# A change to a kernel

A Trainium2 kernel in Tile. Each change is traced through the code before it is run; then its result is given, and at the end why.

## The inputs

From the reference program:

~~~python
D_MODEL = 1024
BATCH = 1
SEQ = 256
DEPTH = 2
DEC_BATCH = 1
DEC_SEQ = 1024
PAST_LEN = 128
N_MIXERS = 2
N_GLA = (DEPTH + 1) // 2
N_SG = DEPTH // 2
GLA_HEADS = 4
GLA_DK = D_MODEL // 2
GLA_DV = D_MODEL
GLA_HK = GLA_DK // GLA_HEADS
GLA_HV = GLA_DV // GLA_HEADS
GLA_RANK = 16
GLA_TAU = 16.0
GLA_CHUNK = 64
SG_CHUNK = 128
SG_GROUPS = 4
SG_WIDTH = D_MODEL
SG_GD = SG_WIDTH // SG_GROUPS
FFN_HIDDEN = -(-8 * D_MODEL // 768) * 256
EPS = 1e-6
kernel_name = 'hybrid_gla_sgu_adaln_encoder'
_first_inputs = setup_inputs
_narrow_inputs = setup_inputs
~~~

The reference program's inputs, by name, type and shape:

~~~text
x_prompt: float32 [1, 256, 1024]
x_sample: float32 [1, 1024, 1024]
c_prompt: float32 [1, 1024]
c_sample: float32 [1, 1024]
norm_g: float32 [2, 4, 1024]
w_ada: float32 [2, 1024, 6144]
b_ada: float32 [2, 6144]
gla_w_in: float32 [1, 1024, 3072]
gla_w_gk1: float32 [1, 2, 1024, 16]
gla_w_gk2: float32 [1, 2, 16, 512]
gla_b_gk: float32 [1, 2, 512]
gla_g_head: float32 [1, 256]
gla_w_out: float32 [1, 1024, 1024]
sg_w_in: float32 [1, 1024, 2048]
sg_b_in: float32 [1, 2048]
sg_ln_g: float32 [1, 1024]
sg_ln_b: float32 [1, 1024]
sg_w_s: float32 [1, 4, 128, 128]
sg_b_s: float32 [1, 4, 128]
sg_w_out: float32 [1, 1024, 1024]
ffn_w_in: float32 [2, 1024, 5632]
ffn_w_out: float32 [2, 2816, 1024]
~~~

## The kernel

This version passes the check below. Parts that the changes do not touch are left out, as marked.

~~~python
from contextlib import ExitStack
import concourse.bass as bass
import concourse.tile as tile
from concourse import mybir
from concourse._compat import with_exitstack
from concourse.masks import make_identity
F32 = mybir.dt.float32
F32R = mybir.dt.float32r
U32 = mybir.dt.uint32
AF = mybir.ActivationFunctionType
ALU = mybir.AluOpType
PSUM = bass.MemoryType.PSUM
DRAM = bass.MemoryType.DRAM
D = 1024
KD = 8
NP = 256
NS = 1024
HID = 2816
NH = HID // 128
HEADS = 4
EPS = 1e-6
GELU_A = 0.7978845608028654
GELU_B = 0.044715 * GELU_A
BLK = {"A": 512, "B": 512, "C": 256}
COND = {"A": 0, "B": 0, "C": 1}
ORDER = ["C", "A", "B"]
# ... lines 27 to 32 stand in the diff
    tc: tile.TileContext,
    x_prompt, x_sample, c_prompt, c_sample, norm_g, w_ada, b_ada,
    gla_w_in, gla_w_gk1, gla_w_gk2, gla_b_gk, gla_g_head, gla_w_out,
    sg_w_in, sg_b_in, sg_ln_g, sg_ln_b, sg_w_s, sg_b_s, sg_w_out,
    ffn_w_in, ffn_w_out, y_prompt, y_sample,
):
    nc = tc.nc
    pe, act, dve, pool, dma = nc.tensor, nc.scalar, nc.vector, nc.gpsimd, nc.sync.dma_start
    const = ctx.enter_context(tc.tile_pool(name="const", bufs=1))
    hp = ctx.enter_context(tc.tile_pool(name="hp", bufs=1))
    rawp = ctx.enter_context(tc.tile_pool(name="rawp", bufs=3))
    up = ctx.enter_context(tc.tile_pool(name="up", bufs=DRING))
    psp = ctx.enter_context(tc.tile_pool(name="psp", bufs=1, space=PSUM))
    drp = ctx.enter_context(tc.tile_pool(name="drp", bufs=1, space=DRAM))
    uid = [0]
    def nm(s):
        uid[0] += 1
        return f"{s}_{uid[0]}"
    def ps_mm(wide=True):
        ps_mm.i += 1
        if wide and ps_mm.i % 5 >= 2:
            return ps_so()
        return psp.tile([128, 512], F32, tag="mm", bufs=2, name=nm("pmm"))
    ps_mm.i = 0
    def ps_ax():
        return psp.tile([128, 512], F32, tag="ax", bufs=3, name=nm("pax"))
    def ps_so():
        return psp.tile([128, 512], F32, tag="so", bufs=3, name=nm("pso"))
    ident = const.tile([128, 128], F32)
    make_identity(nc, ident)
    ones_d = const.tile([128, 128], F32)
    pool.memset(ones_d, 1.0 / D)
    eps_t = const.tile([128, 1], F32)
    pool.memset(eps_t, EPS)
    vec1 = const.tile([128, 98], F32)
    vec2 = const.tile([128, 96], F32)
    mods = [const.tile([128, 6, 2, 8], F32, name=nm("mods")) for _ in range(2)]
    sct = const.tile([128, 2, 8], F32)
    V_NG, V_GK, V_SGB, V_GH, V_C = 0, 64, 72, 80, 82
    hhi = {b: hp.tile([128, KD, n], F32R, name=nm("hhi" + b)) for b, n in BLK.items()}
    hlo = {b: hp.tile([128, KD, n], F32R, name=nm("hlo" + b)) for b, n in BLK.items()}
# ... lines 74 to 102 stand in the diff
        def next(self, key, ahead=2):
            self.ahead(1)
            k, hi, lo = self.ready.pop(0)
            assert k == key, (k, key)
            self.ahead(ahead)
            return hi, lo
    units = Units()
    class Work:
        def __init__(self):
            self.q = []
            self.credit = 0.0
        def push(self, gen):
            self.q.append(gen)
            return gen
        def tick(self, us):
            self.credit += us
            while self.q and self.credit > 0:
                try:
                    self.credit -= next(self.q[0])
                except StopIteration:
                    self.q.pop(0)
            if not self.q:
                self.credit = 0.0
        def drain(self, gen=None):
            while self.q and (gen is None or gen in self.q):
                g = self.q.pop(0)
                for _ in g:
                    pass
                if g is gen:
                    break
            self.credit = 0.0
    vec = Work()
    fill = Work()
    def drain_with(gen, other):
        while gen in vec.q:
            vec.tick(1.0)
            if other is not None:
                next(other, None)
    def tick(us, rate=0.7):
        vec.tick(us * rate)
        fill.tick(us)
    def cols(w, m, width=128, k0=0, kn=KD):
# ... lines 145 to 153 stand in the diff
        spec_cols(("k", h), W_in, 512 + h * 128)
        for i in range(2):
            spec_half(("v", h, i), W_in, 1024 + h * 256, i)
        for i in range(2):
            spec_cols(("r", h, i), W_in, 2048 + h * 256 + i * 128)
    def spec_out(tag, w):
# ... lines 160 to 178 stand in the diff
    spec_ffn(1)
    def mm3(ps, w, blk, ks=range(KD)):
        hi, lo = w
        for k in ks:
            c = slice(k * 128, (k + 1) * 128)
            pe.matmul(ps, lhsT=hi[:, c], rhs=hhi[blk][:, k, :], start=(k == 0), stop=False)
            pe.matmul(ps, lhsT=hi[:, c], rhs=hlo[blk][:, k, :], start=False, stop=False)
            pe.matmul(ps, lhsT=lo[:, c], rhs=hhi[blk][:, k, :], start=False, stop=(k == KD - 1))
    def mm3_tok(ps, w2, blk, t0):
        i = 0
        for k in range(KD):
            whi, wlo = w2[k // 4]
            c = slice((k % 4) * 256, (k % 4 + 1) * 256)
            t = slice(t0, t0 + 128)
            for l, r in (
                (hhi[blk][:, k, t], whi[:, c]),
                (hlo[blk][:, k, t], whi[:, c]),
                (hhi[blk][:, k, t], wlo[:, c]),
            ):
                pe.matmul(ps, lhsT=l, rhs=r, start=(i == 0), stop=(i == 3 * KD - 1))
                i += 1
    def ada_group(L, g, wp, tag, nb, ahead=0, half=None):
        ps = ps_ax()
        pieces = [(k, hf) for k in range(KD) for hf in ((0,) if half is not None else (0, 1))]
        raws = []
        def load(i):
            k, hf = pieces[i]
            raw = wp.tile([128, 1024], F32, tag=tag, bufs=nb, name=nm("wada"))
            w = w_ada[L, k * 128 : (k + 1) * 128, g * 2048 : (g + 1) * 2048]
            if half is None:
                dma(out=raw, in_=w[:, hf * 1024 : (hf + 1) * 1024])
            else:
                dma(out=raw.rearrange("p (a c) -> p a c", a=2), in_=w.rearrange("p (a h c) -> p a h c", a=2, h=2)[:, :, half, :])
            raws.append(raw)
        for i, (k, hf) in enumerate(pieces):
# ... lines 214 to 216 left out
            raw = raws[i]
# ... lines 218 to 235 left out
        md = mods[L]
        nh = nq // 2
        fs = slice(0, 8) if half is None else slice(4 * half, 4 * half + 4)
        for vv in range(2):
# ... lines 240 to 255 left out
    def act_set(name, after):
        with tc.issue_after(after.ins):
            act.preload_act_table_set(name)
    def log_exp_set(after):
        act_set("natural_log_exp_and_others", after)
    def sq_add(acc, a, k, p):
        n = a.shape[-1]
        if k == 0:
            act.activation(acc, a, AF.Square)
        else:
            sq = p.tile([128, n], F32, tag="sq", name=nm("sq"))
            act.activation(sq, a, AF.Square)
            dve.tensor_add(acc, acc, sq)
    def rstd_of(acc, n, p, ones=ones_d, exp=False):
# ... lines 270 to 285 left out
    def col(md, v, cd, k):
        return md[:, v, cd, k : k + 1]
    last_hi = [None]
    def apply_norm(blk, L, first, xt, r, keep=None, ks=range(KD)):
        n, cd, f = BLK[blk], COND[blk], BLK[blk] / 512
        md = mods[L]
        vsh, vsc = (0, 1) if first else (3, 4)
        last = None
        for k in ks:
            sh = col(md, vsh, cd, k)
# ... lines 296 to 302 left out
            last = (k, u, sh)
# ... lines 304 to 309 left out
    def post_norm(blk, L, first, y, acc, xs, xd, p, acc2=None, pre=None):
        n, cd, f = BLK[blk], COND[blk], BLK[blk] / 512
        md = mods[L]
        vg = 2 if first else 5
        kn = 512 // n
# ... lines 315 to 320 left out
        for k in range(KD):
            if k % kn == 0:
                xk = pre.pop(0)
# ... lines 324 to 337 left out
    def load_piece(p, src, blk, i):
        n = BLK[blk]
        kn = 512 // n
        t = p.tile([128, kn, n], F32, tag="xk", bufs=3, name=nm("xk"))
        dma(out=t, in_=src[blk][:, i * kn : (i + 1) * kn, :])
        return t
    def split_h(blk, k, a):
        act.copy(hhi[blk][:, k, :], a)
        dve.tensor_sub(hlo[blk][:, k, :], a, hhi[blk][:, k, :].bitcast(F32))
    def old_heads(blk, ld, hs=range(6)):
        kn = 512 // BLK[blk]
# ... lines 349 to 358 left out
    gl1 = tc.tile_pool(name="gl1", bufs=1, reuse_waits="tile")
# ... lines 360 to 364 left out
    def vproj(blk, wv, rate=1.0):
        nt = BLK[blk] // 128
        v = (g1p if blk != "B" else glp[0]).tile([128, nt, 256], F32, tag="v" + blk, name=nm("v"))
# ... lines 368 to 374 left out
    with tc.tile_pool(name="st", bufs=1, reuse_waits="tile") as st:
# ... lines 376 to 378 left out
        dma(out=rows1[V_C : V_C + 8, :], in_=c_sample.rearrange("a (k p) -> (a k) p", p=128))
        dma(out=rows1[V_C + 8 : V_C + 16, :], in_=c_prompt.rearrange("a (k p) -> (a k) p", p=128))
        dma(out=rows1[V_NG : V_NG + 64, :], in_=ngr)
        dma(out=rows1[V_GK : V_GK + 8, :], in_=gla_b_gk[0].rearrange("e (h p) -> (e h) p", p=128))
        dma(out=rows1[V_SGB : V_SGB + 8, :], in_=sg_b_in[0, 0:1024].rearrange("(k p) -> k p", p=128))
        dma(out=rows1[V_GH : V_GH + 2, :], in_=gla_g_head[0].rearrange("(k p) -> k p", p=128))
        dma(out=rows2, in_=b_ada.rearrange("l (k p) -> (l k) p", p=128))
# ... lines 386 to 393 left out
        src = {"A": (x_sample[0], 0), "B": (x_sample[0], 512), "C": (x_prompt[0], 0)}
# ... lines 395 to 397 left out
        def load_x(blk, tiles=None, bank=ps_mm):
# ... lines 399 to 404 left out
                a = rawp.tile([128, D], F32, tag="raw", name=nm("xtok"))
# ... lines 406 to 411 left out
                    (act.copy if hf or blk == "B" else dve.tensor_copy)(
                        t[:, 4 * hf : 4 * hf + 4, i * 128 : (i + 1) * 128], ps.rearrange("p (j t) -> p j t", j=4)
                    )
        class STP:
            def tile(self, shape, dt, tag, name):
                return st.tile(shape, dt, tag=tag, bufs=3 if tag == "r" else 2, name=name)
        stp = STP()
        accs = {}
        def norm_b():
            n = BLK["B"]
            acc = st.tile([128, n], F32, tag="accB", bufs=1, name=nm("acc"))
# ... lines 423 to 430 left out
            accs[blk] = st.tile([128, BLK[blk]], F32, tag="acc" + blk, bufs=1, name=nm("acc"))
# ... lines 432 to 435 left out
            def tile(self, shape, dt, tag, bufs, name):
                self.i += 1
                return up.tile(shape, dt, tag=("uhi", "ulo")[self.i % 2], name=name)
# ... lines 439 to 445 left out
        g1hi = up.tile([128, 1024], F32R, tag="uhi", name=nm("g1hi"))
        raw = rawp.tile([128, 1024], F32, tag="raw", name=nm("raw"))
# ... lines 448 to 466 left out
        def gk1(ps, blk, ks=range(KD)):
# ... lines 468 to 472 left out
            tmp = stp.tile([128, BLK[blk]], F32, tag="sq", name=nm("g1t"))
# ... lines 474 to 483 left out
        def qk(blk, wq, wk, rate=0.7):
            n = BLK[blk]
            us_ = 5.2 * n / 512
# ... lines 487 to 493 left out
        def products(i, blk, n=0):
# ... lines 495 to 530 left out
        vec.drain(gen_b)
        ps = ps_mm(False)
# ... lines 533 to 536 left out
    with tc.tile_pool(name="gl", bufs=1, reuse_waits="tile") as gl:
        glp[0] = gl
        NTQ = 6
# ... lines 540 to 550 left out
        raw = rawp.tile([128, 1024], F32, tag="raw", name=nm("raw"))
# ... lines 552 to 555 left out
        for e in range(2):
            hi, lo = w2[e]
            b0 = 64 * e
# ... lines 559 to 562 left out
        def tq(n):
            return gl.tile([128, n], F32, tag="tq", bufs=NTQ, name=nm("tq"))
        def prep(h, e, blk, out):
            n = BLK[blk]
            f = n / 512
            nt, nch = n // 128, n // 64
# ... lines 569 to 574 left out
            t1, t2 = tq(n), tq(n)
# ... lines 576 to 584 left out
            if e == 0:
                dve.tensor_tensor_scan(t1, rm, t2, 0.0, ALU.mult, ALU.add)
                last = v1[:, :, 63:64]
            else:
                dve.tensor_tensor_scan(t1[:, ::-1], rm, t2[:, ::-1], 0.0, ALU.mult, ALU.add)
                last = v1[:, :, 0:1]
# ... lines 591 to 604 left out
            t3 = lambda a: a.rearrange("p (t c) -> p t c", c=128)
            t4 = lambda a: a.rearrange("p (t c j) -> p t c j", c=2, j=64)
# ... lines 607 to 613 left out
            j0, j1 = (128, 0) if e == 0 else (0, 1)
# ... lines 615 to 622 left out
        def step(h, e, blk, pr):
            n = BLK[blk]
            nt = n // 128
# ... lines 626 to 628 left out
            tiles = list(range(nt)) if e == 0 else list(range(nt))[::-1]
# ... lines 630 to 643 left out
            for i in range(nt):
                for j in range(2):
                    c0 = i * 128 + j * 64
# ... lines 647 to 650 left out
            pb = pbuf[blk]
# ... lines 652 to 660 left out
            for j, i in enumerate(tiles):
                S = state[e]
                c0 = i * 128
                first = seq_first and j == 0
                last = seq_last and j == nt - 1
# ... lines 666 to 694 left out
            def tile(self, shape, dt, tag, name):
                return tq(shape[1])
        tqp = TQP()
        r_done = set()
        def rproj(h, pairs):
            ws = {}
            for d, blk in pairs:
# ... lines 702 to 705 left out
                hi, lo = ws[d]
# ... lines 707 to 717 left out
        def head_norm(blk):
# ... lines 719 to 721 left out
            acc = tq(n)
# ... lines 723 to 730 left out
        def head_gate(h, blk):
# ... lines 732 to 734 left out
            gs = []
# ... lines 736 to 752 left out
        def old_load(blk):
            kn = 512 // BLK[blk]
# ... lines 755 to 760 left out
        RATES = (
# ... lines 762 to 764 left out
        for h in range(HEADS):
            if h > 0:
# ... lines 767 to 769 left out
                vec.drain()
# ... lines 771 to 775 left out
            wv = [units.next(("v", h, i), 2 - i) for i in range(2)] if h else wv0
# ... lines 777 to 780 left out
            vec.drain()
            fill.drain()
            pairs = [(d, b) for b in ORDER for d in range(2)] if h == 3 else [(d, b) for d in range(2) for b in ORDER]
            fill.push(rproj(h, pairs))
            for i, (e, blk) in enumerate(STEPS):
# ... lines 786 to 788 left out
                rate = RATES[h == 3][e][blk]
                for y, us_ in enumerate(step(h, e, blk, preps.pop(0))):
# ... lines 791 to 795 left out
                    if e == 0:
                        vec.tick(1.8 if h < 3 or blk != "A" else 1.0)
                for _ in nxt_prep:
                    pass
                if h == 3:
                    if e == 0:
                        vec.push(head_norm(blk))
                        vec.push(head_gate(h, blk))
                    if i >= 2 and i != 4:
                        ob = {2: "C", 3: "A", 5: "B"}[i]
                        while (3, ob) not in r_done:
                            fill.tick(1.0)
                        if ob != "B":
                            vec.push(old_heads(ob, old_load(ob)))
                elif e == 0:
                    vec.push(head_norm(blk))
            fill.drain()
            if h == 3:
                units.ahead(4)
                break
            for blk in ORDER:
                vec.push(head_gate(h, blk))
        vec.drain()
    gl1.__exit__(None, None, None)
# ... lines 820 to 829 stand in the diff
            ys = {b: ytile(b) for b in blks}
            acc = {b: acc_tile(b) for b in blks}
            if p == 0:
                order = [(m, "C") for m in range(4)] + [(m, "A") for m in range(4)]
                order += [(m, b) for m in range(4, 8) for b in blks]
            else:
                order = [(m, "B") for m in range(8)]
            w = {}
            for m, b in order:
                if m not in w:
                    w[m] = units.next((tag, p, m), 1 if p == 0 and m < 4 else 2)
                ps = ps_mm()[:, : BLK[b]]
                mm3(ps, w[m], b)
                act.copy(ys[b][:, m, :], ps)
                sq_add(acc[b], ys[b][:, m, :], m, bt)
                tick(5.2 * BLK[b] / 512, 1.0 if p else 0.9)
            if p == 0:
# ... lines 847 to 852 stand in the diff
                    vec.push(gens[b])
        return gens
    def boundary(blk, L, first, y, acc, xs, xd):
        if xd is None:
            yield from post_norm(blk, L, first, y, acc, xs, xd, bt)
            return
        acc2 = acc_tile(blk)
        yield from post_norm(blk, L, first, y, acc, xs, xd, bt, acc2)
        yield 1.5
# ... lines 862 to 946 stand in the diff
    def ffn0_done(blk, y, acc):
        nxt[blk] = boundary(blk, 0, False, y, acc, x_dr[1], x_dr[2])
# ... lines 949 to 955 stand in the diff
            dma(out=t, in_=src_row.partition_broadcast(128))
            return t
        bv = bc_row(sg_b_in[0, 1024:2048], 1024)
        lng = bc_row(sg_ln_g[0], 1024)
        bsb = sg.tile([128, 4, 128], F32)
        dma(out=bsb.rearrange("p g t -> p (g t)"), in_=sg_b_s[0].rearrange("g t -> (g t)").partition_broadcast(128))
        wst = sg.tile([128, 4, 128], F32)
        eps4 = sg.tile([128, 1], F32)
        pool.memset(eps4, 4.0 * EPS)
        def gelu2(x, out):
            w = x.shape[-1]
            t = bt.tile([128, w], F32, tag="sq", name=nm("ge"))
            with tc.issue_after(last_hi[0].ins):
                act.activation(t, x, AF.Square, scale=GELU_B**0.5)
            dve.scalar_tensor_tensor(out=t, in0=t, scalar=GELU_A, in1=x, op0=ALU.add, op1=ALU.mult)
# ... lines 971 to 989 stand in the diff
            v = vv[blk]
            nt = BLK[blk] // 128
            if half == 0:
                bns[blk] = sg.tile([128, nt, 2, 6], F32, tag="bn" + blk, bufs=1, name=nm("bn"))
            for i in range(nt):
                a = v[:, i, half * 512 : (half + 1) * 512]
                gelu2(a, a)
                yield 1.3
                dve.bn_stats(bns[blk][:, i, half, :], a)
                yield 0.6
        def ln_stats(blk):
            nt = BLK[blk] // 128
            mv = sg.tile([128, nt, 2], F32, tag="mv" + blk, bufs=1, name=nm("mv"))
            for i in range(nt):
                dve.bn_aggr(mv[:, i, :], bns[blk][:, i, :, :])
            rs = sg.tile([128, nt, 1], F32, tag="rs" + blk, bufs=1, name=nm("rs"))
            tt = sg.tile([128, nt, 1], F32, tag="tt", bufs=2, name=nm("tt"))
# ... lines 1007 to 1009 left out
            dve.scalar_tensor_tensor(out=tt, in0=var, scalar=eps4, in1=tt, op0=ALU.add, op1=ALU.mult)
            dve.tensor_scalar(tt, tt, -0.5, 1.5, ALU.mult, ALU.add)
# ... lines 1012 to 1014 left out
        def ln_apply(blk, half, lnb):
            v = vv[blk]
            mv, rs = mvs[blk]
            c = slice(half * 512, (half + 1) * 512)
            for i in range(BLK[blk] // 128):
                dve.scalar_tensor_tensor(out=v[:, i, c], in0=v[:, i, c], scalar=mv[:, i, 0:1], in1=lng[:, c], op0=ALU.subtract, op1=ALU.mult)
                dve.scalar_tensor_tensor(out=v[:, i, c], in0=v[:, i, c], scalar=rs[:, i, :], in1=lnb[:, c], op0=ALU.mult, op1=ALU.add)
                yield 1.3
        us = {}
        def u_pre(m, blk, w):
            n = BLK[blk]
            ps = ps_mm()[:, :n]
            mm3(ps, w, blk)
            u = sg.tile([128, n], F32, tag="u" + blk, bufs=2, name=nm("u"))
            act.activation(u, ps, AF.Identity, bias=vec1[:, V_SGB + m : V_SGB + m + 1])
            us[m, blk] = u
        def u_gelu(m):
            for blk in ORDER:
                gelu2(us[m, blk], us[m, blk])
                yield 1.3 * BLK[blk] / 512
        raw = rawp.tile([128, 1024], F32, tag="raw", name=nm("raw"))
        dma(out=raw[:, 0:512].rearrange("p (g s) -> p g s", g=4), in_=sg_w_s[0].rearrange("g t s -> t g s"))
        pw = ps_ax()
        for g in range(4):
# ... lines 1039 to 1045 stand in the diff
            if ada is not None:
                fill.push(ada)
                fill.push(ada_group(1, 2, rawp, "raw", 3))
            if blk == "A":
# ... lines 1050 to 1066 stand in the diff
        for half in range(2):
            for blk in ORDER:
                vec.push(ln_apply(blk, half, lnb))
        def u_proj(m, blk, w):
            u_pre(m, blk, w)
            u = us[m, blk]
            gelu2(u, u)
            tick(5.2 * BLK[blk] / 512, 0.7)
        def spatial(m, blk, spill=True):
            n = BLK[blk]
            nt = n // 128
            g = m // 2
            ps = ps_ax()[:, :n]
            for i in range(nt):
                pe.matmul(ps[:, i * 128 : (i + 1) * 128], lhsT=vv[blk][:, i, m * 128 : (m + 1) * 128], rhs=wst[:, g, :], start=True, stop=True)
            t = bt.tile([128, n], F32, tag="t", name=nm("sp"))
            dve.tensor_add(
                t.rearrange("p (t c) -> p t c", c=128), ps.rearrange("p (t c) -> p t c", c=128),
                bsb[:, g, :].unsqueeze(1).to_broadcast([128, nt, 128]),
            )
            u = us[m, blk]
# ... lines 1088 to 1090 left out
        def reload(blk):
            n = BLK[blk]
            kn = 512 // n
# ... lines 1094 to 1107 left out
        for m in range(1, 6):
            w = units.next(("su", m))
            if m == 1:
# ... lines 1111 to 1113 left out
                while len(vec.q) > 3:
                    vec.drain(vec.q[0])
# ... lines 1116 to 1119 left out
            if m == 2:
                vec.drain(vec.q[0]) if len(vec.q) > 3 else None
            if m == 5:
                vec.drain()
            for blk in ORDER:
                spatial(m - 1, blk)
        for blk in ORDER:
            spatial(5, blk)
        w67 = [units.next(("su", m)) for m in (6, 7)]
        for blk in ORDER:
# ... lines 1130 to 1133 left out
        vec.drain()
        fill.drain()
    gens = out_proj("so", 1, x_dr[2], x_dr[3])
    units.ahead(3)
    with tc.tile_pool(name="f1", bufs=1, reuse_waits="tile") as fp:
        dst = {"A": (y_sample[0], 0), "B": (y_sample[0], 512), "C": (y_prompt[0], 0)}
        def emit(blk, y, i, ot, hf):
            ps = ps_mm()
            for j in range(4):
                pe.transpose(ps[:, j * 128 : (j + 1) * 128], y[:, hf * 4 + j, i * 128 : (i + 1) * 128], ident)
            act.copy(ot[:, hf * 512 : (hf + 1) * 512], ps)
        def rows_out(blk, y):
            d, o = dst[blk]
            for i in range(BLK[blk] // 128):
                ot = rawp.tile([128, D], F32, tag="raw", name=nm("ot"))
                for hf in range(2):
                    emit(blk, y, i, ot, hf)
                    yield 0.7
                dma(out=d[o + i * 128 : o + (i + 1) * 128, :], in_=ot)
        def rows_c():
            ts = []
            for hf in range(2):
                t = rawp.tile([128, 4, 256], F32, tag="raw", name=nm("xc"))
# ... lines 1157 to 1163 stand in the diff
                    for j in range(4):
                        pe.transpose(ps[:, j * 128 : (j + 1) * 128], ts[hf][:, j, i * 128 : (i + 1) * 128], ident)
                    act.copy(ots[i][:, hf * 512 : (hf + 1) * 512], ps)
                    yield 0.6
            fin["ots"] = ots
        def rows_y(y, tiles, ks):
            for k in ks:
                for i, ps in enumerate(tiles):
                    pe.transpose(ps[:, (k % 4) * 128 : (k % 4 + 1) * 128], y[:, k, i * 128 : (i + 1) * 128], ident)
        def ffn1_each(blk, m, y):
            if blk != "C":
                return
            act.activation(y[:, m, :], y[:, m, :], AF.Copy, scale=col(mods[1], 5, 1, m))
            if m == 6:
                vec.drain(fin["rows_c"])
                fin["t0"] = [ps_ax() for _ in range(2)]
                rows_y(y, fin["t0"], range(4))
        def finish_c(y, acc):
            d, o = dst["C"]
            ots = fin["ots"]
            t1 = [ps_mm() for _ in range(2)]
            rows_y(y, t1, range(4, 7))
            ms = ps_ax()[:, 0:2]
            for i in range(2):
                pe.matmul(ms[:, i : i + 1], lhsT=acc[:, i * 128 : (i + 1) * 128], rhs=ones_d[:, 0:1], start=True, stop=True)
            rows_y(y, t1, [7])
            r = newton(ms, 2, fp)
            for hf, ts in enumerate((fin["t0"], t1)):
                for i, ps in enumerate(ts):
                    c = slice(hf * 512, (hf + 1) * 512)
                    dve.scalar_tensor_tensor(out=ots[i][:, c], in0=ps, scalar=r[:, i : i + 1], in1=ots[i][:, c], op0=ALU.mult, op1=ALU.add)
                    dma(out=d[o + i * 128 : o + (i + 1) * 128, c], in_=ots[i][:, c])
        fin = {}
        def ffn1_done(blk, y, acc):
            fin[blk] = y
            if blk == "C":
                vec.drain()
                finish_c(y, acc)
                return
            vec.push(post_norm(blk, 1, False, y, acc, x_dr[3], None, bt))
# ... lines 1204 to 1210 stand in the diff
    "x_prompt", "x_sample", "c_prompt", "c_sample", "norm_g", "w_ada", "b_ada",
    "gla_w_in", "gla_w_gk1", "gla_w_gk2", "gla_b_gk", "gla_g_head", "gla_w_out",
    "sg_w_in", "sg_b_in", "sg_ln_g", "sg_ln_b", "sg_w_s", "sg_b_s", "sg_w_out",
    "ffn_w_in", "ffn_w_out",
]
_OUTS = [((1, 256, 1024), "float32"), ((1, 1024, 1024), "float32")]
def kernel(**inputs):
    import numpy as _np
    import concourse.bacc as _bacc
    import concourse.tile as _tile
# ... lines 1221 to 1224 left out
    for name in _INS:
        a = _np.ascontiguousarray(inputs[name])
        arrays[f"in_{name}_dram"] = a
        args.append(nc.dram_tensor(f"in_{name}_dram", a.shape, _mybir.dt.from_np(a.dtype), kind="ExternalInput").ap())
    for i, (shape, dtype) in enumerate(_OUTS):
        dt = _mybir.dt.from_np(_np.dtype(dtype))
        args.append(nc.dram_tensor(f"out_{i}_dram", shape, dt, kind="ExternalOutput").ap())
# ... lines 1232 to 1235 left out
~~~

## The check

Each version is built for the chip and then run in the instruction-level simulator with its race detector on. The run must end, and the outputs must be finite and agree with the reference within bounds. A version can fail by a data race, a semaphore race, a deadlock, NaN or inf, wrong values, a read of memory that it has not written, or a refusal by the build. The simulator fills memory that was never written with NaN and refuses most reads of bytes that still belong to an earlier tile. Tile gives a tile its slot at its first write; tiles of one tag take their slots in the order in which the code first writes them, while other ready work may be reordered; a deadlock over slots is found when the kernel is built.

## Change 1, to the kernel above

~~~diff
--- before.py
+++ after.py
@@ -27,6 +27,7 @@
 DRING = 5
 END_RATE = 1.05
 VR = 1.2
+NPL = 2
 @with_exitstack
 def encoder_kernel(
     ctx: ExitStack,
@@ -74,29 +75,58 @@
     x_dr = [{b: drp.tile([128, KD, n], F32, name=nm("xdr" + b)) for b, n in BLK.items()} for _ in range(4)]
     r_dr = [{b: drp.tile([128, 2, n], F32, name=nm("rdr" + b)) for b, n in BLK.items()} for _ in range(2)]
     og_dr = [{b: drp.tile([128, KD, n], F32, name=nm("ogdr" + b)) for b, n in BLK.items()} for _ in range(2)]
+    g_dr = [{b: drp.tile([128, NH, n], F32, name=nm("gdr" + b)) for b, n in BLK.items()} for _ in range(2)]
     class Units:
         def __init__(self):
             self.specs = []
             self.ready = []
             self.pos = 0
-            self.extra = None
-        def load(self):
-            key, src, shape, extra = self.specs[self.pos]
-            self.pos += 1
+            self.n = 0
+            self.spare = None
+            self.pair = None
+        def raw(self, src, shape):
             raw = rawp.tile([128, 1024], F32, tag="raw", name=nm("raw"))
             if shape is None:
                 dma(out=raw, in_=src)
             else:
-                dma(out=raw.rearrange("p (a b) -> p a b", b=shape), in_=src)
-            if extra:
-                hi = self.extra.tile([128, 1024], F32R, tag="xhi", name=nm("xhi"))
-                lo = self.extra.tile([128, 1024], F32R, tag="xlo", name=nm("xlo"))
+                a, b = src.shape[1], src.shape[2]
+                dma(out=raw[:, : a * b].rearrange("p (a b) -> p a b", b=b), in_=src)
+            return raw
+        def parts(self, raw):
+            self.n += 1
+            if self.spare is not None and self.n % 6 == 0:
+                both = self.spare()
+                hi, lo = both[:, 0, :], both[:, 1, :]
             else:
                 hi = up.tile([128, 1024], F32R, tag="uhi", name=nm("uhi"))
                 lo = up.tile([128, 1024], F32R, tag="ulo", name=nm("ulo"))
             act.copy(hi, raw)
             dve.tensor_sub(lo, raw, hi.bitcast(F32))
-            self.ready.append((key, hi, lo))
+            return hi, lo
+        def load(self):
+            key, src, shape = self.specs[self.pos]
+            self.pos += 1
+            if key[0] == "ua":
+                self.pair = [self.raw(x, 128) for x in src]
+                w = self.pair[0]
+            elif key[0] == "us":
+                w = self.sums()
+            elif key[0] == "ub":
+                w = self.pair[1]
+            elif key[0] == "ut":
+                w = self.sum[:, 2:4, :].rearrange("p s c -> p (s c)")
+            else:
+                w = self.raw(src, shape)
+            self.ready.append((key, *self.parts(w)))
+        def sums(self):
+            a, b = self.pair
+            s = self.sum = self.sum_tile()
+            a1, a2, b1, b2 = a[:, 0:512], a[:, 512:1024], b[:, 0:512], b[:, 512:1024]
+            dve.tensor_add(s[:, 0, :], b1, b2)
+            dve.tensor_sub(s[:, 1, :], s[:, 0, :], a1)
+            dve.tensor_sub(s[:, 2, :], a1, b1)
+            dve.tensor_sub(s[:, 3, :], a2, s[:, 1, :])
+            return s[:, 0:2, :].rearrange("p s c -> p (s c)")
         def ahead(self, n):
             while len(self.ready) < n and self.pos < len(self.specs):
                 self.load()
@@ -145,9 +175,9 @@
         v = w.rearrange("(k p) m -> p k m", p=128)
         return v[:, k0 : k0 + kn, m : m + width]
     def spec_cols(key, w, c0):
-        units.specs.append((key, cols(w, c0), 128, False))
+        units.specs.append((key, cols(w, c0), 128))
     def spec_half(key, w, c0, i):
-        units.specs.append((key, cols(w, c0, 256, 4 * i, 4), 256, False))
+        units.specs.append((key, cols(w, c0, 256, 4 * i, 4), 256))
     W_in = gla_w_in[0]
     for h in range(HEADS):
         spec_cols(("q", h), W_in, h * 128)
@@ -160,19 +190,28 @@
         for p in range(2):
             for m in range(8):
                 spec_cols((tag, p, m), w, m * 128)
+    CHUNKS = [(0, 2)] + [(j, 4) for j in range(2, NH, 4)]
     def spec_ffn(L):
-        for j in range(0, NH, 2):
-            for jj in (j, j + 1):
-                spec_cols(("a", L, jj), ffn_w_in[L], jj * 128)
-                spec_cols(("b", L, jj), ffn_w_in[L], HID + jj * 128)
-            for jj in (j, j + 1):
-                units.specs.append((("o", L, jj), ffn_w_out[L][jj * 128 : (jj + 1) * 128, :], None, jj == j + 1))
+        wi, wo = ffn_w_in[L], ffn_w_out[L]
+        for j in range(NPL):
+            spec_cols(("a", L, j), wi, j * 128)
+            spec_cols(("b", L, j), wi, HID + j * 128)
+        for j in range(NPL, NH):
+            pair = (cols(wi, j * 128), cols(wi, HID + j * 128))
+            for u in ("ua", "us", "ub", "ut"):
+                units.specs.append(((u, L, j), pair, None))
+        for j0, kn in CHUNKS[:-1]:
+            w = 1024 // kn
+            for m0 in range(0, 1024, w):
+                units.specs.append((("o", L, j0, m0), cols(wo, m0, w, j0, kn), w))
+        for j in range(CHUNKS[-1][0], NH):
+            units.specs.append((("o", L, j), wo[j * 128 : (j + 1) * 128, :], None))
     spec_out("go", gla_w_out[0])
     spec_ffn(0)
     spec_cols(("su", 0), sg_w_in[0], 0)
-    for g in range(4):
-        for i in range(2):
-            spec_half(("sv", g, i), sg_w_in[0], 1024 + g * 256, i)
+    for hf in range(2):
+        for i in range(4):
+            units.specs.append((("sv", hf, i), cols(sg_w_in[0], 1024 + hf * 512, 512, 2 * i, 2), 512))
     for m in range(1, 8):
         spec_cols(("su", m), sg_w_in[0], m * 128)
     spec_out("so", sg_w_out[0])
@@ -820,10 +859,20 @@
     yp = ctx.enter_context(tc.tile_pool(name="yp", bufs=1, reuse_waits="tile"))
     bt = ctx.enter_context(tc.tile_pool(name="bt", bufs=2, reuse_waits="tile"))
     vec.push(old_heads("B", lambda k: load_piece(bt, og_dr[0], "B", k)))
+    class Halves:
+        def __init__(self, tiles, per):
+            self.tiles, self.per = tiles, per
+        def __getitem__(self, at):
+            p, k, c = at
+            return self.tiles[k // self.per][p, k % self.per, c]
+    def ypart(blk, h, dt=F32, shape=None):
+        return yp.tile(shape or [128, 4 if blk != "C" else KD, BLK[blk]], dt, tag=f"y{blk}{h}", name=nm("y"))
     def ytile(blk):
-        return yp.tile([128, KD, BLK[blk]], F32, tag="y" + blk, name=nm("y"))
+        hs = (0, 1) if blk != "C" else (0,)
+        return Halves([ypart(blk, h) for h in hs], KD // len(hs))
     def acc_tile(blk):
         return bt.tile([128, BLK[blk]], F32, tag="acc" + blk, bufs=1, name=nm("acc"))
+    y_of = {}
     def out_proj(tag, L, xs, xd):
         gens = {}
         for p, blks in enumerate((["C", "A"], ["B"])):
@@ -847,6 +896,7 @@
                 vec.drain()
                 fill.drain()
                 units.ahead(2)
+            y_of.update(ys)
             for b in blks:
                 gens[b] = boundary(b, L, True, ys[b], acc[b], xs, xd)
                 if p == 0:
@@ -862,85 +912,196 @@
         r = rstd_of(acc2, BLK[blk], bt)
         yield 2.3 * BLK[blk] / 512
         yield from apply_norm(blk, L if first else L + 1, not first, y, r)
-    def ffn(L, gens_in, fp, done, each=None):
-        units.extra = fp
-        ys, acc = {}, {}
-        for j in range(0, NH, 2):
-            last = j == NH - 2
-            order = ["A", "B", "C"] if (last and L == 1) else ORDER
-            ua, ub, uo = [], [], []
-            for ib, blk in enumerate(order):
-                n = BLK[blk]
-                us_ = 5.2 * n / 512
-                rate = 0.8 if j == 0 else END_RATE if each is not None and last and blk == "C" else 0.7
-                if j == 0:
-                    ada = None
-                    if L == 0 and blk == "B":
-                        ada = ada_group(1, 0, rawp, "raw", 3, 2)
-                    drain_with(gens_in[blk], ada)
-                    if ada is not None:
-                        fill.push(ada)
-                    if blk == "A":
-                        vec.push(gens_in["B"])
-                    ys[blk] = ytile(blk)
-                if last:
-                    acc[blk] = acc_tile(blk)
-                gs = []
-                for jj in range(2):
-                    if ib == 0:
-                        ua.append(units.next(("a", L, j + jj), 2 if jj == 0 else 1))
-                        ub.append(units.next(("b", L, j + jj), 2 if jj == 0 else 1))
-                    pa = ps_mm()[:, :n]
-                    mm3(pa, ua[jj], blk)
-                    s = bt.tile([128, n], F32, tag="sq", name=nm("s"))
-                    silu = act.activation(s, pa, AF.Silu)
-                    if last and each is not None and blk == "C" and jj == 1:
-                        act_set("abs_reciprocal_sqrt_and_small", silu)
-                    tick(us_, rate)
-                    pb = ps_mm()[:, :n]
-                    mm3(pb, ub[jj], blk)
-                    dve.tensor_mul(s, s, pb)
-                    g = fp.tile([128, 2, n], F32R, tag=f"g{n}", bufs=3 if n == 512 else 2, name=nm("g"))
-                    act.copy(g[:, 0, :], s)
-                    dve.tensor_sub(g[:, 1, :], s, g[:, 0, :].bitcast(F32))
-                    gs.append(g)
-                    tick(us_, rate)
+    def ffn_in(L, gens_in, fp):
+        md = mods[L]
+        gd = g_dr[L]
+        T = {}
+        def split_t(t, hi, lo, i):
+            act.copy(hi, t[:, i, :])
+            dve.tensor_sub(lo, t[:, i, :], hi.bitcast(F32))
+        def combos(ya, yb):
+            a0, a1, b0, b1 = ya.tiles + yb.tiles
+            sh = [col(md, 3, 0, 4 + i) for i in range(4)]
+            dsh = bt.tile([128, 4], F32, tag="dsh", bufs=1, name=nm("dsh"))
+            dve.tensor_sub(dsh, md[:, 3, 0, 4:8], md[:, 3, 0, 0:4])
+            for i in range(4):
+                dve.tensor_sub(b0[:, i, :], a0[:, i, :], b0[:, i, :])
+                yield 0.7
+                dve.scalar_tensor_tensor(out=a0[:, i, :], in0=a1[:, i, :], scalar=dsh[:, i : i + 1], in1=a0[:, i, :], op0=ALU.add, op1=ALU.subtract)
+                yield 0.7
+                dve.scalar_tensor_tensor(out=a1[:, i, :], in0=a1[:, i, :], scalar=sh[i], in1=b0[:, i, :], op0=ALU.add, op1=ALU.subtract)
+                yield 0.7
+                dve.scalar_tensor_tensor(out=b1[:, i, :], in0=b1[:, i, :], scalar=sh[i], in1=a1[:, i, :], op0=ALU.add, op1=ALU.subtract)
+                yield 0.7
+            for i in range(4):
+                split_t(b0, hhi["A"][:, i, :], hlo["A"][:, i, :], i)
+                yield 0.7
+            T[2] = ypart("B", 0, F32R), ypart("C", 0, F32R, [128, 4, 512])
+            T[3] = tuple(fp.tile([128, 4, 512], F32R, tag=f"t3{p}", name=nm("t3")) for p in "hl")
+            for n, t in ((2, a1), (3, a0)):
+                for i in range(4):
+                    split_t(t, T[n][0][:, i, :], T[n][1][:, i, :], i)
+                    yield 0.7
+            T[4] = ypart("A", 1, F32R), fp.tile([128, 4, 512], F32R, tag="t4l", name=nm("t4"))
+            for i in range(4):
+                split_t(b1, T[4][0][:, i, :], T[4][1][:, i, :], i)
+                yield 0.7
+        def x_part(blk, h):
+            return tuple(t[blk][:, 4 * h : 4 * h + 4, :] for t in (hhi, hlo))
+        def seven(ps, w, half, x, start):
+            hi, lo = w
+            xh, xl = x
+            for k in range(4):
+                c = slice((4 * half + k) * 128, (4 * half + k + 1) * 128)
+                for l, r in ((hi, xh), (hi, xl), (lo, xh)):
+                    pe.matmul(ps, lhsT=l[:, c], rhs=r[:, k, :], start=start, stop=(k == 3 and l is lo), skip_group_check=True)
+                    start = False
+        def store(blk, j, s):
+            dma(out=gd[blk][:, j, :], in_=s)
+        def plain(blk, j, w, part, s=None):
+            n = BLK[blk]
+            ps = (ps_mm() if s is None or blk != "C" else ps_ax())[:, :n]
+            mm3(ps, w, blk)
+            if part == 0:
+                s = bt.tile([128, n], F32, tag="sq", name=nm("s"))
+                act.activation(s, ps, AF.Silu)
+            else:
+                dve.tensor_mul(s, s, ps)
+                store(blk, j, s)
+            return s
+        ua, ub = [], []
+        for ib, blk in enumerate(ORDER):
+            us_ = 5.4 * BLK[blk] / 512
+            ada = None
+            if L == 0 and blk == "B":
+                ada = ada_group(1, 0, rawp, "raw", 3, 2)
+            drain_with(gens_in[blk], ada)
+            if ada is not None:
+                fill.push(ada)
+            if blk == "A":
+                vec.push(gens_in["B"])
+            if blk == "B":
+                tp = vec.push(combos(*(y_of[b] for b in "AB")))
+            for j in range(NPL):
                 if ib == 0:
-                    uo.append(units.next(("o", L, j), 1))
-                    uo.append(units.next(("o", L, j + 1), 0))
-                pss = {}
-                def part(m, jj):
-                    c = slice(m * 128, (m + 1) * 128)
-                    if jj == 0:
-                        pss[m] = ps_mm()[:, :n]
-                    ps = pss[m]
-                    hi, lo = uo[jj]
-                    g = gs[jj]
-                    pe.matmul(ps, lhsT=hi[:, c], rhs=g[:, 0, :], start=(jj == 0), stop=False)
-                    pe.matmul(ps, lhsT=hi[:, c], rhs=g[:, 1, :], start=False, stop=False)
-                    pe.matmul(ps, lhsT=lo[:, c], rhs=g[:, 0, :], start=False, stop=(jj == 1))
-                NF = 4
-                for m in range(NF):
-                    part(m, 0)
-                for m in range(8):
-                    if m >= NF:
-                        part(m, 0)
-                    part(m, 1)
-                    yk = ys[blk][:, m, :]
-                    if j == 0:
-                        act.copy(yk, pss[m])
-                    else:
-                        dve.tensor_add(yk, yk, pss[m])
-                    if last:
-                        sq_add(acc[blk], yk, m, bt)
-                        if each is not None:
-                            each(blk, m, ys[blk])
-                    tick(us_ / 4, rate)
-                if last:
-                    done(blk, ys[blk], acc[blk])
-            if j == 2 and L == 0:
-                fill.drain()
-            units.ahead(4 if not last else 3)
+                    ua.append(units.next(("a", L, j), 2))
+                    ub.append(units.next(("b", L, j), 1))
+                s = plain(blk, j, ua[j], 0)
+                tick(us_, 0.8)
+                plain(blk, j, ub[j], 1, s)
+                tick(us_, 0.8)
+        vec.drain(tp)
+        units.spare = lambda: ypart("B", 1, F32R, [128, 2, 1024])
+        units.sum_tile = lambda: ypart("A", 0)
+        for j in range(NPL, NH):
+            last = j == NH - 1
+            wa, ws, wb, wt = [units.next((u, L, j), 0) for u in ("ua", "us", "ub", "ut")]
+            a, c = ps_so(), ps_ax()
+            t1 = bt.tile([128, 512], F32, tag="t", name=nm("c11"))
+            u2 = bt.tile([128, 512], F32, tag="r", name=nm("u2"))
+            seven(a, wa, 0, x_part("B", 0), True)
+            act.copy(t1, a)
+            tick(2.7, 0.7)
+            seven(c, wa, 1, x_part("B", 1), True)
+            dve.tensor_add(t1, t1, c)
+            act.activation(t1, t1, AF.Silu)
+            tick(2.7, 0.7)
+            units.ahead(2)
+            pc = ps_ax()[:, :256]
+            mm3(pc, wa, "C")
+            sc = bt.tile([128, 256], F32, tag="xk", bufs=3, name=nm("sc"))
+            act.activation(sc, pc, AF.Silu)
+            tick(2.9, 0.7)
+            seven(a, ws, 1, T[2], False)
+            act.copy(u2, a)
+            tick(2.7, 0.7)
+            b = psp.tile([128, 512], F32, tag="mm", bufs=2, name=nm("pmm"))
+            seven(b, ws, 0, x_part("A", 0), True)
+            c22 = bt.tile([128, 512], F32, tag="sq", name=nm("c22"))
+            act.copy(c22, b)
+            tick(2.7, 0.7)
+            if not last:
+                units.ahead(3)
+            seven(a, wt, 0, T[3], False)
+            dve.tensor_add(c22, c22, a)
+            tick(2.7, 0.7)
+            pc = ps_ax()[:, :256]
+            mm3(pc, wb, "C")
+            dve.tensor_mul(sc, sc, pc)
+            store("C", j, sc)
+            tick(2.9, 0.7)
+            if last:
+                gl = vec.push(g_load(L, 0))
+            else:
+                units.ahead(4)
+            seven(a, wb, 1, T[4], False)
+            dve.tensor_mul(t1, t1, a)
+            store("B", j, t1)
+            tick(2.7, 0.7)
+            seven(b, wt, 1, x_part("A", 1), False)
+            t2 = bt.tile([128, 512], F32, tag="xk", bufs=3, name=nm("c12"))
+            dve.tensor_add(t2, u2, b)
+            act.activation(t2, t2, AF.Silu)
+            dve.tensor_mul(t2, t2, c22)
+            store("A", j, t2)
+            tick(2.7, 0.7)
+        units.spare = None
+        units.ahead(2)
+    def g_load(L, c):
+        j0, kn = CHUNKS[c]
+        for blk in ("B", "A", "C"):
+            n = BLK[blk]
+            per = 512 // n
+            for i in range(0, kn, per):
+                t = bt.tile([128, per, n], F32, tag="xk", bufs=3, name=nm("gk"))
+                dma(out=t, in_=g_dr[L][blk][:, j0 + i : j0 + i + per, :])
+                yield 0.1
+                for q in range(per):
+                    split_h(blk, (j0 + i + q) % 8, t[:, q, :])
+                    yield 0.7 * n / 512
+    def ffn_out(L, done, each=None):
+        ys, acc = {b: ytile(b) for b in BLK}, {}
+        def product(ws, blk, m, c, at):
+            j0, kn = CHUNKS[c]
+            n = BLK[blk]
+            ps = ps_mm()[:, :n]
+            for i in range(kn):
+                hi, lo, cs = at(i)
+                k = (j0 + i) % 8
+                pe.matmul(ps, lhsT=hi[:, cs], rhs=hhi[blk][:, k, :], start=(i == 0), stop=False)
+                pe.matmul(ps, lhsT=hi[:, cs], rhs=hlo[blk][:, k, :], start=False, stop=False)
+                pe.matmul(ps, lhsT=lo[:, cs], rhs=hhi[blk][:, k, :], start=False, stop=(i == kn - 1))
+            yk = ys[blk][:, m, :]
+            if c == 0:
+                act.copy(yk, ps)
+            else:
+                dve.tensor_add(yk, yk, ps)
+        for c, (j0, kn) in enumerate(CHUNKS[:-1]):
+            vec.drain()
+            gl = vec.push(g_load(L, c + 1))
+            w = 1024 // kn
+            for m0 in range(0, 1024, w):
+                u = units.next(("o", L, j0, m0), 2)
+                for blk in ("B", "A", "C"):
+                    for m in range(m0 // 128, (m0 + w) // 128):
+                        cs = lambda i, m=m: (*u, slice(i * w + m * 128 - m0, i * w + m * 128 - m0 + 128))
+                        product(u, blk, m, c, cs)
+                        tick(0.69 * kn * BLK[blk] / 512, 0.7)
+        vec.drain()
+        c = len(CHUNKS) - 1
+        j0, kn = CHUNKS[c]
+        us = [units.next(("o", L, j0 + i), 3 - i) for i in range(kn)]
+        for blk in ["A", "B", "C"] if L == 1 else ORDER:
+            acc[blk] = acc_tile(blk)
+            rate = END_RATE if each is not None and blk == "C" else 0.7
+            for m in range(KD):
+                product(us, blk, m, c, lambda i: (*us[i], slice(m * 128, (m + 1) * 128)))
+                sq_add(acc[blk], ys[blk][:, m, :], m, bt)
+                if each is not None:
+                    each(blk, m, ys[blk])
+                tick(0.69 * kn * BLK[blk] / 512, rate)
+            done(blk, ys[blk], acc[blk])
+        units.ahead(3)
     gens = out_proj("go", 0, x_dr[0], x_dr[1])
     units.ahead(3)
     nxt = {}
@@ -949,7 +1110,8 @@
         if blk != "B":
             vec.push(nxt[blk])
     with tc.tile_pool(name="f0", bufs=1, reuse_waits="tile") as fp:
-        ffn(0, gens, fp, ffn0_done)
+        ffn_in(0, gens, fp)
+    ffn_out(0, ffn0_done)
     with tc.tile_pool(name="sg", bufs=1, reuse_waits="tile") as sg:
         def bc_row(src_row, n):
             t = sg.tile([128, n], F32, tag="bc", bufs=2, name=nm("bc"))
@@ -971,19 +1133,23 @@
             act.activation(t, t, AF.Tanh)
             dve.scalar_tensor_tensor(out=out, in0=t, scalar=1.0, in1=x, op0=ALU.add, op1=ALU.mult)
         vv = {}
-        def sv_proj(g, blk, wv, rate=0.55):
+        def sv_proj(hf, blk, wv, rate=0.8):
             nt = BLK[blk] // 128
             if blk not in vv:
-                vv[blk] = ytile(blk).rearrange("p k n -> p (k n)").rearrange("p (t d) -> p t d", d=1024)
+                parts = ytile(blk).tiles
+                vv[blk] = Halves([t.rearrange("p k n -> p (k n)").rearrange("p (t d) -> p t d", d=1024) for t in parts], 2)
             v = vv[blk]
-            for i in range(0, nt, 2):
+            c = slice(hf * 512, (hf + 1) * 512)
+            for i in range(nt):
                 ps = ps_mm()
-                for s in range(2):
-                    mm3_tok(ps[:, s * 256 : (s + 1) * 256], wv, blk, (i + s) * 128)
-                dve.tensor_add(
-                    v[:, i : i + 2, g * 256 : (g + 1) * 256], ps.rearrange("p (t d) -> p t d", t=2),
-                    bv[:, g * 256 : (g + 1) * 256].unsqueeze(1).to_broadcast([128, 2, 256]),
-                )
+                t = slice(i * 128, (i + 1) * 128)
+                for k in range(KD):
+                    whi, wlo = wv[k // 2]
+                    w = slice((k % 2) * 512, (k % 2 + 1) * 512)
+                    pe.matmul(ps, lhsT=hhi[blk][:, k, t], rhs=whi[:, w], start=(k == 0), stop=False)
+                    pe.matmul(ps, lhsT=hlo[blk][:, k, t], rhs=whi[:, w], start=False, stop=False)
+                    pe.matmul(ps, lhsT=hhi[blk][:, k, t], rhs=wlo[:, w], start=False, stop=(k == KD - 1))
+                dve.tensor_add(v[:, i, c], ps, bv[:, c])
                 tick(5.2, rate)
         mvs, bns = {}, {}
         def gelu_v(blk, half):
@@ -1039,7 +1205,7 @@
             pe.transpose(pw[:, g * 128 : (g + 1) * 128], raw[:, g * 128 : (g + 1) * 128], ident)
         dve.tensor_copy(wst.rearrange("p g t -> p (g t)"), pw)
         w_u0 = units.next(("su", 0), 2)
-        w01 = [[units.next(("sv", g, i), 2 - i if g == 0 else 1 - i) for i in range(2)] for g in range(2)]
+        w0 = [units.next(("sv", 0, i), (2, 1, 1, 0)[i]) for i in range(4)]
         for blk in ORDER:
             ada = ada_group(1, 1, rawp, "raw", 3, 2) if blk == "B" else None
             drain_with(nxt[blk], ada)
@@ -1050,17 +1216,15 @@
                 vec.push(nxt["B"])
             u_pre(0, blk, w_u0)
             tick(5.2 * BLK[blk] / 512, 0.7)
-            for g in range(2):
-                if blk == "B":
-                    units.ahead(1 + 2 * g)
-                sv_proj(g, blk, w01[g], 0.8)
+            if blk == "B":
+                units.ahead(1)
+            sv_proj(0, blk, w0)
         for blk in ORDER:
             vec.push(gelu_v(blk, 0))
         vec.push(u_gelu(0))
-        w23 = [[units.next(("sv", g, i), 2 - i if g == 2 else 1 - i) for i in range(2)] for g in (2, 3)]
+        w1 = [units.next(("sv", 1, i), (2, 1, 1, 0)[i]) for i in range(4)]
         for ib, blk in enumerate(ORDER):
-            for g in (2, 3):
-                sv_proj(g, blk, w23[g - 2], 0.8)
+            sv_proj(1, blk, w1)
             vec.push(gelu_v(blk, 1))
             vec.push(ln_stats(blk))
         lnb = bc_row(sg_ln_b[0], 1024)
@@ -1157,7 +1321,7 @@
                 dma(out=t, in_=x_dr[3]["C"][:, 4 * hf : 4 * hf + 4, :])
                 ts.append(t)
             yield 2.0
-            ots = [fp.tile([128, D], F32, tag="g512", bufs=3, name=nm("ot")) for _ in range(2)]
+            ots = [fp.tile([128, D], F32, tag=f"t3{p}", name=nm("ot")) for p in "hl"]
             for hf in range(2):
                 for i in range(2):
                     ps = ps_ax()
@@ -1204,7 +1368,8 @@
             if blk == "B":
                 fin["rows_c"] = vec.push(rows_c())
             vec.push(rows_out(blk, y))
-        ffn(1, gens, fp, ffn1_done, ffn1_each)
+        ffn_in(1, gens, fp)
+        ffn_out(1, ffn1_done, ffn1_each)
         fill.drain()
         vec.drain()
 _INS = [
~~~

### Trace

1. Diff in order.
- `NPL = 2` is a new constant; `g_dr` is a new DRAM buffer, [128, 22, n] per block and layer.
- `Units` loses `extra` and gains `n`, `spare`, `pair`, `raw`, `parts`, `sums`. Every sixth unit may go to a `spare` tile instead of `up`.
- Specs become 3-tuples. `spec_ffn` now emits plain, paired and `o` units in chunks; `sv` units become 2 k-rows by 512.
- `ytile` returns `Halves` over tags `yA0`, `yA1`, `yB0`, `yB1`, `yC0`; `y_of` keeps them.
- `ffn` splits into `ffn_in` (seven products), `g_load` and `ffn_out`.
- `sv_proj` uses 512-wide outputs; `ots` moves to tags `t3h`/`t3l`; callers follow.

2. Are the seven products right? `sums` gives s0 = b1+b2, s1 = s0-a1, s2 = a1-b1, s3 = a2-s1. `combos` makes b0 = xA0-xB0 (T1), a0 = xA1-xA0 (T3), a1 = xA1-T1 (T2), b1 = xB1-T2 (minus the usual T4). Bank `a` holds a1·xB0, then + s1·T2 (U2, copied to `u2`), + s2·T3 (U3), + b2·(xB1-T2), which is the b product of block B. Bank `b` holds s0·T1, copied to `c22`, then + s3·xA1, and `u2 + b` is the a product of block A. `c22 + a` is the b product of A. All four results match Winograd's form. The shift terms assume that the y tiles hold the normalised value without shift; the lines in `apply_norm` that would show it are left out.

3. Do the tile reuses in `combos` clash? `T[2]` takes `yB0` and `yC0`: b0 is last read by `split_t(b0, hhi["A"]...)`, written just before, and block C's y was consumed before its plain products. `T[4]` takes `yA1` after `split_t(a1, T[2]...)`. `units.sum_tile` takes `yA0` after T3 was split, and `vec.drain(tp)` precedes it. Overwriting `hhi["A"][:, 0:4]` comes after A's plain products, because `combos` is pushed only at block B, the third of `ORDER`. These reuses are ordered.

4. Does `g_load` overwrite operands in use? Chunk 0 writes k = 0, 1; it is pushed at the last j before `seven(b, wt, 1, x_part("A", 1), False)`, which reads k = 4..7. Chunks then use k = 2..5, then 6, 7, 0, 1, then 2..5, then 6, 7, 0, 1, then 2..5, so consecutive chunks are disjoint. `vec.drain()` ends each load before its chunk is multiplied. `g_dr` entries are stored before they are loaded.

5. Space: the y tags are 8 KiB each, 40 KiB as before. The `fp` pool holds three 8 KiB tags, 24 KiB, against 8 + 12 + 4 KiB formerly. Growth is negligible.

6. Who may still hold the spare tile when `ys` needs it? `units.spare = lambda: ypart("B", 1, F32R, [128, 2, 1024])` uses tag `yB1` with one buffer. In `ffn_out`, `ytile("B")` also has a tile with that tag, first written when m reaches 4. The question is whether an `o` unit can live in the spare. Its place depends on `self.n % 6 == 0`, so n is counted by hand.
- GLA: per head q, k, two v, two r, that is 6; four heads give n = 1..24.
- `go`: 2 × 8 = 16 units, n = 25..40.
- FFN 0 plain: a and b for two j, n = 41..44.
- Pairs: 20 values of j by 4 units, n = 45..124.
- So ("o", 0, 0, 0) is n = 125 and ("o", 0, 0, 512) is n = 126 = 6 × 21.
`parts` is new and is called only from `load`, so no other caller shifts n.

7. Is `spare` still set when n = 126 is loaded? At a middle trip, j = 20, the end calls `units.ahead(4)`, which readies the four units of j = 21 (n = 121..124). At j = 21 the four `units.next(..., 0)` calls empty `ready`. Then, unguarded by `last`, comes `units.ahead(2)` after the second `seven`. It loads n = 125 and n = 126. `units.spare = None` stands only after the loop. Hence unit 126 takes `both = self.spare()`, and its hi and lo lie in the `yB1` slot. The later guards `if not last` skip only `ahead(3)` and `ahead(4)`; they do not reach this call.

8. Follow unit 126 into `ffn_out(0, ...)`. Chunk 0 is (0, 2), so w = 512. The first unit, m0 = 0, serves m = 0..3 of B, A, C; writes to `ys["B"]` go to `yB0`, released by then since T[2] is finished. The second unit, m0 = 512, is unit 126. The first product is blk = "B", m = 4: matmuls with hi and lo from the spare, then `act.copy(yk, ps)` with `yk = ys["B"][:, 4, :]`. `Halves` sends k = 4 to `self.tiles[1]`, the `yB1` tile, whose first write this is. Its slot must wait until the spare's last reader is done.

9. Can those readers finish? The same `u` serves B m = 4..7, then A m = 4..7, then C m = 4..7: twelve products, the last of them reading the spare at C m = 7. Each takes a bank from `ps_mm()`, which rotates over two `mm` and three `so` slots, five in all. The four B banks can be freed only by `act.copy` into the `yB1` tile, which waits. One more product may start in the fifth bank; the next wants a bank that a waiting B copy holds. So the A and C matmuls that would release the spare never all run, and the B copy never gets its slot. The reordering of ready work cannot help, because each edge is a data or slot dependence and tiles of one tag go in code order.

10. Could the B copies escape by the pool's `bufs`? `yp` has `bufs=1`, and `ypart` passes no other `bufs`. The cycle therefore stands.

11. Layer 1 check: after FFN 0 (4 + 80 + 22 = 106) n = 146; the SGU's 8 `su` and 8 `sv` units give 162, `so` gives 178, plain 182, pairs 262, so the second `o` unit is n = 264 = 6 × 44. It has the same cycle.

12. Remaining places, briefly. `sv_proj`: each half tile of 2048 floats is viewed as two rows of 1024, indexed by `k // 2`, and C's two rows fit one tile. The `sv` weights are [128, 2, 512], sliced by `k % 2`. `ots` fits its 8 KiB slot. `sum_tile` is set before any `us` load: at the NPL products `next(("b", L, 1), 1)` leaves only the first `ua` ready.

13. Weighing: the arithmetic, chunk indices and half-tile views close as far as printed. The certain fault is the slot cycle between the spare tile of `yB1`, still holding ("o", 0, 0, 512), and the new `ys["B"]` second half on that one-buffer tag. It does not depend on timing, and occurs in layer 0. A slot deadlock is found when the kernel is built, before any values exist. The forecast is a deadlock.

Verdict before the run: it deadlocks (chance of passing: 5 in 100).

### Result

The version deadlocked.

~~~text
DeadlockException: Deadlock detected!
Tile bc_2112_14184 (needed by I-14185, InstDMACopy from kernel.py::1118) is waiting for a slot of tag 'bc' of pool 'sg' (bufs=2); all of that tag's slots are held by bc_1963_13062, bc_1964_13064.
Tile y_1642_10612 (needed by I-10773, InstTensorCopy from kernel.py::1076) is waiting for a slot of tag 'yB1' of pool 'yp' (bufs=1); all of that tag's slots are held by y_1627_10457.
Tile uhi_1722_11178 (needed by I-11180, InstTensorCopy from kernel.py::103) is waiting for a slot of tag 'uhi' of pool 'up' (bufs=5); all of that tag's slots are held by uhi_1645_10616, uhi_1670_10762, uhi_1685_10864, uhi_1704_10998, uhi_1713_11088.
Tile raw_1758_11490 (needed by I-11491, InstDMACopy from kernel.py::93) is waiting for a slot of tag 'raw' of pool 'rawp' (bufs=3); all of that tag's slots are held by raw_1721_11176, raw_1730_11266, raw_1749_11400.
Tile pso_1677_10806 (needed by I-10807, InstMatmult from kernel.py::1071) is waiting for a slot of tag 'so' of pool 'psp' (bufs=3); all of that tag's slots are held by pso_1672_10766, pso_1673_10774, pso_1674_10782.
Tile gk_1734_11286 (needed by I-11287, InstDMACopy from kernel.py::1057) is waiting for a slot of tag 'xk' of pool 'bt' (bufs=3); all of that tag's slots are held by gk_1696_10934, gk_1697_10938, gk_1700_10962.
Tile pmm_1719_11148 (needed by I-11149, InstMatmult from kernel.py::1071) is waiting for a slot of tag 'mm' of pool 'psp' (bufs=2); all of that tag's slots are held by pmm_1675_10790, pmm_1715_11092.
If the tiles on a line above must be live at the same time, raise bufs= for their tag or give some of them another tag.
  line 1397, in kernel: with _tile.TileContext(nc) as tc:
~~~

## Trying a fix

Steps 6 to 10 found it: y_1642_10612 is `ys["B"]`'s second half, waiting on `yB1`; y_1627_10457 is the spare under ("o", 0, 0, 512). Full tags `so` and `mm` are step 9's banks. `units.spare` must end before the last trip's `units.ahead(2)`, which also covers step 11.

~~~diff
--- before.py
+++ after.py
@@ -1007,4 +1007,6 @@
             act.activation(t1, t1, AF.Silu)
             tick(2.7, 0.7)
+            if last:
+                units.spare = None
             units.ahead(2)
             pc = ps_ax()[:, :256]
~~~

Units 126 and 264 now take `up` slots, so `yB1` is free once the paired products end. In the last trip six units meet five `up` slots, but the sixth waits only for `wa`, whose last reader `mm3(pc, wa, "C")` needs nothing from it. No space is added. The main risk is a value fault the deadlock hid: `combos` rests on left-out lines of `apply_norm`. A pass is somewhat more likely than not. Chance of passing: 69 in 100.

The patched version passed the check.

The run bears out that the cycle was the only fault the check could see, values included; the patched version was not run on a chip. The patch cures it, adding no waits beyond those of the `up` ring. It gives up the spare slot for units 126 and 264, leaving the later `units.spare = None` redundant. "Full tags `so` and `mm` are step 9's banks" is false for one `mm` bank: pmm_1675 is the B product at m = 7, but pmm_1715 belongs to a product of the next chunk.

## Why change 1 failed

The deciding rule, from the check's description, is that a tile takes its slot at its first write, and tiles of one tag are first written in code order. With one buffer, the holder's last reader must therefore not depend on the next tile's first write. Before the change, the extra `o` units used tags of their own, `xhi` and `xlo`, so no `y` tile waited for a weight.

On a chip. The build stops while the instructions are being ordered, so no program exists and nothing reaches a chip.

The trace in hindsight. Steps 6 to 9 decided it: unit 126 in the spare, `spare` still set, then the first write of `yB1`; the counts recompute.

Step 9's "One more product may start in the fifth bank" holds, but it is not the whole count: that product could finish, and the `mm` slot it freed went on to later products, as pmm_1715 shows. The next product in code order does stick at pso_1677, so the cycle stands.

Step 11's layer 1 cycle (264 = 6 × 44) never ran by itself; the patched version closes it with the same line. Step 2's shift terms rested on left-out lines; the patched version's pass supports them.

To carry over. When a change lends a one-buffer tag's slot to prefetched operands by a running counter, count which operand lands there across the phase boundary, and check that its last reader does not depend on the next tile of that tag.
